# HGRN2 scan: intra-block score matmuls reworked from 128×128 products to 64-row, 64-column pieces

A Trainium2 kernel in Tile, reviewed for correctness before it was run.

## The reference

~~~python
import math
import jax, jax.numpy as jnp
from jax import lax
import numpy as np
D_MODEL = 1024
BATCH = 1
SEQ = 512
DEPTH = 2
DEC_BATCH = 1
DEC_SEQ = 256
PAST_LEN = 128
N_MIXERS = 3
D_FF = 2816
NORM_EPS = 1e-6
HG_HEADS = 8
HG_KDIM = D_MODEL // HG_HEADS
HG_VDIM = D_MODEL // HG_HEADS
HG_CHUNK = 64
SW_HEADS = 16
SW_KV_HEADS = 4
SW_HEAD_DIM = D_MODEL // SW_HEADS
SW_WINDOW = 128
SW_BLOCK = 128
ROPE_THETA = 500000.0
ROPE_DIMS = SW_HEAD_DIM // 4
GRID_W = 64
NA_HEADS = 16
NA_HEAD_DIM = D_MODEL // NA_HEADS
NA_MAX_ROWS = 8
NA_COLS = 16
NA_QCOLS = 16
NA_KSPAN = NA_QCOLS + NA_COLS
N_LAYERS_A = len(range(0, DEPTH, N_MIXERS))
N_LAYERS_B = len(range(1, DEPTH, N_MIXERS))
N_LAYERS_C = len(range(2, DEPTH, N_MIXERS))
kernel_name = "hybrid_hgrn2_swa_natten_macaron_encoder"
F32 = jnp.float32
def rmsnorm(x, g):
    xf = x.astype(F32)
    y = xf * lax.rsqrt(jnp.mean(xf * xf, axis=-1, keepdims=True) + NORM_EPS)
    return (y * g.astype(F32)).astype(x.dtype)
def swiglu_ffn(x, w1, w2):
    gate, up = jnp.split(x @ w1, 2, axis=-1)
    return (jax.nn.silu(gate) * up) @ w2
def gla_chunk_scan(q, k, v, logf):
    B, T, H, K = q.shape
    V = v.shape[-1]
    C = HG_CHUNK
    N = T // C
    def to_chunks(a):
        return jnp.moveaxis(a.reshape(B, N, C, H, a.shape[-1]), 1, 0)
    qc, kc, vc, fc = to_chunks(q), to_chunks(k), to_chunks(v), to_chunks(logf)
    incl = jnp.asarray(np.tril(np.ones((C, C), dtype=bool)))
    def step(S, inp):
        qi, ki, vi, fi = inp
        qf, kf, vf = qi.astype(F32), ki.astype(F32), vi.astype(F32)
        b = jnp.cumsum(fi.astype(F32), axis=1)
        o_inter = jnp.einsum('bchk,bhkv->bchv', qf * jnp.exp(b), S)
        rel = b[:, :, None] - b[:, None, :]
        rel = jnp.where(incl[None, :, :, None, None], rel, -jnp.inf)
        A = jnp.einsum('bthk,btshk,bshk->bhts', qf, jnp.exp(rel), kf)
        o_intra = jnp.einsum('bhts,bshv->bthv', A, vf)
        b_end = b[:, -1]
        k_dec = kf * jnp.exp(b_end[:, None] - b)
        S_new = jnp.exp(b_end)[..., None] * S + jnp.einsum('bchk,bchv->bhkv', k_dec, vf)
        return S_new, (o_inter + o_intra).astype(v.dtype)
    S0 = jnp.zeros((B, H, K, V), F32)
    _, o = lax.scan(step, S0, (qc, kc, vc, fc))
    return jnp.moveaxis(o, 0, 1).reshape(B, T, H, V)
def hgrn2_mixer(x, w_in, w_o, g_norm, lb):
    B, T, _ = x.shape
    H, K, V = HG_HEADS, HG_KDIM, HG_VDIM
    q, i, g, f_fw, f_bw = jnp.split(x @ w_in, 5, axis=-1)
    q = q.reshape(B, T, H, K)
    i = i.reshape(B, T, H, V)
    def gates(fpre, lbd):
        lbd = lbd.astype(F32)
        f = lbd + (1.0 - lbd) * jax.nn.sigmoid(fpre.astype(F32))
        logf = jnp.log(f).reshape(B, T, H, K)
        k = (1.0 - f).reshape(B, T, H, K).astype(x.dtype)
        return k, logf
    k_f, logf_f = gates(f_fw, lb[0])
    k_b, logf_b = gates(f_bw, lb[1])
    o_fwd = gla_chunk_scan(q, k_f, i, logf_f)
    rev = lambda a: jnp.flip(a, axis=1)
    o_bwd = rev(gla_chunk_scan(rev(q), rev(k_b), rev(i), rev(logf_b)))
    o = (o_fwd + o_bwd).astype(F32)
    o = o * lax.rsqrt(jnp.mean(o * o, axis=-1, keepdims=True) + NORM_EPS)
    o = o * g_norm.astype(F32).reshape(H, V)
    o = o.reshape(B, T, H * V).astype(x.dtype) * jax.nn.silu(g)
    return o @ w_o
def rope_partial(x):
    T = x.shape[1]
    half = ROPE_DIMS // 2
    inv = jnp.exp(-jnp.arange(half, dtype=F32) * (2.0 / ROPE_DIMS) * math.log(ROPE_THETA))
    ang = jnp.arange(T, dtype=F32)[:, None] * inv[None, :]
    cos = jnp.cos(ang)[None, :, None, :]
    sin = jnp.sin(ang)[None, :, None, :]
    xr = x[..., :ROPE_DIMS].astype(F32)
    x1, x2 = xr[..., :half], xr[..., half:]
    rot = jnp.concatenate([x1 * cos - x2 * sin, x2 * cos + x1 * sin], axis=-1)
    return jnp.concatenate([rot.astype(x.dtype), x[..., ROPE_DIMS:]], axis=-1)
def window_gqa_mixer(x, w_qkv, w_o, sinks):
    B, T, _ = x.shape
    Hq, Hk, d = SW_HEADS, SW_KV_HEADS, SW_HEAD_DIM
    G = Hq // Hk
    L = SW_BLOCK
    nb = T // L
    q, k, v = jnp.split(x @ w_qkv, [Hq * d, Hq * d + Hk * d], axis=-1)
    q = rope_partial(q.reshape(B, T, Hq, d))
    k = rope_partial(k.reshape(B, T, Hk, d))
    v = v.reshape(B, T, Hk, d)
    pad = ((0, 0), (L, L), (0, 0), (0, 0))
    kb = jnp.pad(k, pad).reshape(B, nb + 2, L, Hk, d)
    vb = jnp.pad(v, pad).reshape(B, nb + 2, L, Hk, d)
    kband = jnp.concatenate([kb[:, :-2], kb[:, 1:-1], kb[:, 2:]], axis=2)
    vband = jnp.concatenate([vb[:, :-2], vb[:, 1:-1], vb[:, 2:]], axis=2)
    qb = q.reshape(B, nb, L, Hk, G, d)
    s = jnp.einsum('bnqhgd,bnkhd->bnhgqk', qb, kband).astype(F32) * (d ** -0.5)
    qpos = np.arange(nb)[:, None, None] * L + np.arange(L)[None, :, None]
    kpos = (np.arange(nb)[:, None, None] - 1) * L + np.arange(3 * L)[None, None, :]
    mask = (np.abs(kpos - qpos) <= SW_WINDOW) & (kpos >= 0) & (kpos < T)
    s = jnp.where(jnp.asarray(mask)[None, :, None, None], s, -jnp.inf)
    sink = sinks.astype(F32).reshape(Hk, G)[None, None, :, :, None, None]
    m = jnp.maximum(jnp.max(s, axis=-1, keepdims=True), sink)
    p = jnp.exp(s - m)
    denom = jnp.sum(p, axis=-1, keepdims=True) + jnp.exp(sink - m)
    o = jnp.einsum('bnhgqk,bnkhd->bnqhgd', (p / denom).astype(v.dtype), vband)
    return o.reshape(B, T, Hq * d) @ w_o
def neighbourhood_mixer(x, w_qkv, w_o, rpb):
    B, T, _ = x.shape
    H, d = NA_HEADS, NA_HEAD_DIM
    rows = T // GRID_W
    kr = min(NA_MAX_ROWS, rows)
    q, k, v = jnp.split(x @ w_qkv, 3, axis=-1)
    qg = q.reshape(B, rows, GRID_W, H, d)
    kg = k.reshape(B, rows, GRID_W, H, d)
    vg = v.reshape(B, rows, GRID_W, H, d)
    nqb = GRID_W // NA_QCOLS
    col_start = np.clip(np.arange(nqb) * NA_QCOLS - NA_COLS // 2, 0, GRID_W - NA_KSPAN)
    col_idx = col_start[:, None] + np.arange(NA_KSPAN)[None, :]
    qcol = np.arange(nqb)[:, None] * NA_QCOLS + np.arange(NA_QCOLS)[None, :]
    cs = np.clip(qcol - NA_COLS // 2, 0, GRID_W - NA_COLS)
    kcol = col_idx[:, None, :]
    col_valid = (kcol >= cs[..., None]) & (kcol < cs[..., None] + NA_COLS)
    dc = np.clip(kcol - qcol[..., None], -(NA_COLS - 1), NA_COLS - 1) + NA_COLS - 1
    bias_c = rpb.astype(F32)[:, :, dc]
    bias_c = jnp.where(jnp.asarray(col_valid)[None, None], bias_c, -jnp.inf)
    scale = d ** -0.5
    def row_block(r):
        rs = jnp.clip(r - kr // 2, 0, rows - kr)
        k_rows = lax.dynamic_slice_in_dim(kg, rs, kr, axis=1)
        v_rows = lax.dynamic_slice_in_dim(vg, rs, kr, axis=1)
        k_blk = k_rows[:, :, col_idx]
        v_blk = v_rows[:, :, col_idx]
        q_row = lax.dynamic_index_in_dim(qg, r, axis=1, keepdims=False)
        q_row = q_row.reshape(B, nqb, NA_QCOLS, H, d)
        s = jnp.einsum('bjqhd,bajchd->bhjqac', q_row, k_blk).astype(F32) * scale
        dr = rs + jnp.arange(kr) - r + NA_MAX_ROWS - 1
        bias = jnp.transpose(bias_c[:, dr], (0, 2, 3, 1, 4))
        s = s + bias[None]
        shp = s.shape
        p = jax.nn.softmax(s.reshape(shp[:4] + (kr * NA_KSPAN,)), axis=-1).reshape(shp)
        o = jnp.einsum('bhjqac,bajchd->bjqhd', p.astype(v.dtype), v_blk)
        return o.reshape(B, GRID_W, H * d)
    o = lax.map(row_block, jnp.arange(rows))
    o = jnp.moveaxis(o, 0, 1).reshape(B, T, H * d)
    return o @ w_o
def run_trunk(x, norm_g, final_norm_g, ffn_w1, ffn_w2, hg_w_in, hg_w_o, hg_g_norm, lb_all,
              sw_w_qkv, sw_w_o, sw_sinks, na_w_qkv, na_w_o, na_rpb):
    ia = ib = ic = 0
    for li in range(DEPTH):
        x = x + 0.5 * swiglu_ffn(rmsnorm(x, norm_g[li, 0]), ffn_w1[li, 0], ffn_w2[li, 0])
        h = rmsnorm(x, norm_g[li, 1])
        kind = li % N_MIXERS
        if kind == 0:
            mix = hgrn2_mixer(h, hg_w_in[ia], hg_w_o[ia], hg_g_norm[ia], lb_all[:, li])
            ia += 1
        elif kind == 1:
            mix = window_gqa_mixer(h, sw_w_qkv[ib], sw_w_o[ib], sw_sinks[ib])
            ib += 1
        else:
            mix = neighbourhood_mixer(h, na_w_qkv[ic], na_w_o[ic], na_rpb[ic])
            ic += 1
        x = x + mix
        x = x + 0.5 * swiglu_ffn(rmsnorm(x, norm_g[li, 2]), ffn_w1[li, 1], ffn_w2[li, 1])
    return rmsnorm(x, final_norm_g)
def setup_inputs(seed: int = 0) -> dict:
    key = jax.random.key(seed)
    ks = jax.random.split(key, 20)
    D = D_MODEL
    nrm = lambda k, shape, s: jax.random.normal(k, shape, F32) * s
    return {
        "x_prompt": nrm(ks[0], (BATCH, SEQ, D), 1.0),
        "x_sample": nrm(ks[1], (DEC_BATCH, DEC_SEQ, D), 1.0),
        "norm_g": 1.0 + nrm(ks[2], (DEPTH, 3, D), 0.02),
        "final_norm_g": 1.0 + nrm(ks[3], (D,), 0.02),
        "ffn_w1": nrm(ks[4], (DEPTH, 2, D, 2 * D_FF), D ** -0.5),
        "ffn_w2": nrm(ks[5], (DEPTH, 2, D_FF, D), D_FF ** -0.5),
        "hg_w_in": nrm(ks[6], (N_LAYERS_A, D, 5 * D), D ** -0.5),
        "hg_w_o": nrm(ks[7], (N_LAYERS_A, HG_HEADS * HG_VDIM, D), (HG_HEADS * HG_VDIM) ** -0.5),
        "hg_g_norm": 1.0 + nrm(ks[8], (N_LAYERS_A, HG_HEADS * HG_VDIM), 0.02),
        "hg_lb": nrm(ks[9], (2, DEPTH, HG_HEADS * HG_KDIM), 0.5),
        "sw_w_qkv": nrm(ks[10], (N_LAYERS_B, D, (SW_HEADS + 2 * SW_KV_HEADS) * SW_HEAD_DIM), D ** -0.5),
        "sw_w_o": nrm(ks[11], (N_LAYERS_B, SW_HEADS * SW_HEAD_DIM, D), (SW_HEADS * SW_HEAD_DIM) ** -0.5),
        "sw_sinks": nrm(ks[12], (N_LAYERS_B, SW_HEADS), 0.5),
        "na_w_qkv": nrm(ks[13], (N_LAYERS_C, D, 3 * NA_HEADS * NA_HEAD_DIM), D ** -0.5),
        "na_w_o": nrm(ks[14], (N_LAYERS_C, NA_HEADS * NA_HEAD_DIM, D), (NA_HEADS * NA_HEAD_DIM) ** -0.5),
        "na_rpb": nrm(ks[15], (N_LAYERS_C, NA_HEADS, 2 * NA_MAX_ROWS - 1, 2 * NA_COLS - 1), 0.1),
    }
def reference(x_prompt, x_sample, norm_g, final_norm_g, ffn_w1, ffn_w2, hg_w_in, hg_w_o,
              hg_g_norm, hg_lb, sw_w_qkv, sw_w_o, sw_sinks, na_w_qkv, na_w_o, na_rpb):
    lb_sm = jax.nn.softmax(hg_lb.astype(F32), axis=1)
    lb_all = jnp.cumsum(lb_sm, axis=1) - lb_sm[:, :1]
    y_prompt = run_trunk(x_prompt, norm_g, final_norm_g, ffn_w1, ffn_w2, hg_w_in, hg_w_o,
                         hg_g_norm, lb_all, sw_w_qkv, sw_w_o, sw_sinks, na_w_qkv, na_w_o, na_rpb)
    y_sample = run_trunk(x_sample, norm_g, final_norm_g, ffn_w1, ffn_w2, hg_w_in, hg_w_o,
                         hg_g_norm, lb_all, sw_w_qkv, sw_w_o, sw_sinks, na_w_qkv, na_w_o, na_rpb)
    return (y_prompt, y_sample)
_drawn_inputs = setup_inputs
def setup_inputs(seed=0):
    import zlib
    import numpy as np
    out = dict(_drawn_inputs(seed))
    spreads = {}
    factors = {'final_norm_g': 27.012,
     'hg_g_norm': 50.97,
     'sw_sinks': 200.0,
     'sw_w_qkv': 5.433,
     'sw_w_o': 5.441}
    for name, (base, spread) in spreads.items():
        noise = np.random.default_rng([zlib.crc32(name.encode()), seed]).standard_normal(out[name].shape)
        drawn = base * np.exp(spread * noise) if base else spread * noise
        out[name] = __import__('jax').numpy.asarray(drawn.astype(out[name].dtype))
    for name, factor in factors.items():
        out[name] = (out[name] * factor).astype(out[name].dtype)
    return out
~~~

## The kernel before

This version passed the check below.

Parts that the change does not touch are left out, as marked.

~~~python
import itertools
import math
from contextlib import ExitStack, nullcontext
import concourse.bass as bass
import concourse.tile as tile
from concourse import mybir
from concourse._compat import with_exitstack
F32 = mybir.dt.float32
F32R = mybir.dt.float32r
U8 = mybir.dt.uint8
AF = mybir.ActivationFunctionType
ALU = mybir.AluOpType
AX = mybir.AxisListType
P = 128
D = 1024
DFF = 2816
NC = D // P
NF = DFF // P
TA, TB = 512, 256
T = TA + TB
NBLK = T // P
EPS = 1e-6
HEADS = 8
LEVELS = 7
KV = 4
GQ = 4
HD = 64
RD = 16
NEG = -3.0e38
SEQS = ((0, TA), (TA, TB))
H = T // 2
HB = H // P
PLAIN = 2
GROUPS = (NF - PLAIN) // 4
WBUFS = 8
RAWBUFS = 4
SLOTS = 21
RING = 1024
UP = ("p1", "p7", "p2", "p5", "p4", "p6", "p3")
DOWN = ("p1", "p2", "p5", "p4", "p7", "p6", "p3")
FACTOR = {"p1": "b00", "p2": "b10", "p3": "b11", "p4": "t4", "p5": "t1", "p6": "t2", "p7": "t3"}
class Trunk:
    def __init__(self, ctx, tc, consts):
        self.tc, self.nc = tc, tc.nc
        pool = lambda name, **kw: ctx.enter_context(tc.tile_pool(name=name, bufs=1, **kw))
# ... lines 46 to 49 left out
        self.sp = pool("stats")
        self.ap = pool("arena")
        self.pp = pool("psum", space=bass.MemoryType.PSUM)
        self.dp = pool("dram", space=bass.MemoryType.DRAM)
        self.uid = 0
        self.deferred = []
        self.queue, self.loaded, self.staged, self.held = [], [], {}, 0
        self.setup(consts)
    def name(self, s):
        self.uid += 1
        return f"{s}_{self.uid}"
    def ps(self, n=512):
        t = self.pp.tile([P, 512], F32, tag="ps", name=self.name("ps"), bufs=8)
        return t[:, :n]
    def tmp(self, n, dt=F32):
        tag, bufs, size = ("tA", 8, TA) if n > TB else ("tB", 2, TB)
        t = self.tp.tile([P, size], dt, tag=tag, name=self.name(tag), bufs=bufs)
        return t[:, :n]
    def big(self, shape, dt=F32):
        return self.ap.tile(shape, dt, tag="big", name=self.name("big"), bufs=SLOTS)
    def stat(self, n, bufs=16):
        t = self.sp.tile([P, 8], F32, tag="stat", name=self.name("stat"), bufs=bufs)
        return t[:, :n]
    def xt(self):
        return self.xp.tile([P, D], F32, tag="x", name=self.name("x"), bufs=NBLK)
    def pairs(self, tiles):
        return [[(t[:, 0, lo : lo + n], t[:, 1, lo : lo + n]) for t in tiles] for lo, n in SEQS]
    def setup(self, consts):
        nc, cp = self.nc, self.cp
        self.consts = consts
        ident, rows = consts[0], consts[4]
        self.eps = cp.tile([P, 1], F32, name="eps")
        nc.vector.memset(self.eps, EPS)
# ... lines 83 to 86 left out
        self.identr = cp.tile([P, P], F32R, name="ident_r")
        nc.vector.tensor_copy(self.identr, raw)
        self.ident = self.identr.bitcast(F32)
        n = sum(r.shape[0] for r in rows)
        cols = self.tmp(P)
        lo = 0
        for r in rows:
            nc.scalar.dma_start(cols[lo : lo + r.shape[0], :], r)
            lo += r.shape[0]
        pt = self.ps(n)
        nc.tensor.transpose(pt, cols[:n, :], self.ident[:n, :n])
        self.cols = cp.tile([P, n], F32, name="cols")
        nc.vector.tensor_copy(self.cols, pt)
    def load_tables(self):
        nc, cp = self.nc, self.cp
        sinks = self.consts[5]
        self.nsinks = cp.tile([P, KV * GQ], F32, name="nsinks")
# ... lines 104 to 121 left out
    def load_next(self):
        key, srcs, shape, how = self.queue.pop(0)
        raws = []
        for src in srcs:
            t = self.wp.tile([P, 1024], F32, tag="wr", name=self.name("wr"), bufs=RAWBUFS)
# ... lines 127 to 131 left out
        if len(raws) == 1:
            steps = self.plain_steps(key, raws[0], shape)
        else:
            steps = self.quad_steps(key, raws, srcs, how)
        self.loaded.append((len(raws), steps))
    def wtile(self):
        return self.wp.tile([P, 1024], F32R, tag="w", name=self.name("w"), bufs=WBUFS)
    def plain_steps(self, key, raw, shape):
        def go():
# ... lines 141 to 144 left out
            self.staged[key] = (hi, lo, 2)
        return [(2, go)]
    def quad_steps(self, key, raws, srcs, order):
        nc = self.nc
        flat = lambda t: t.rearrange("p a b -> p (a b)")
        up = len(raws) == 2
        if up:
            a11, a12, a21, a22 = (flat(t[:, h : h + 4, :]) for t in raws for h in (0, 4))
            three = [srcs[1].rearrange("(k p) c -> p k c", p=P)[:, :4, :]]
        else:
            a11, a12, a21, a22 = (flat(t) for t in raws)
            three = [srcs[2][:, i : i + 1, :] for i in range(2)]
        s3 = []
        for i, src in enumerate(three):
            t = self.wp.tile([P, 512], F32, tag="s3", name=self.name("s3"), bufs=2)
# ... lines 160 to 163 left out
        def split(name, srcs, eng=None):
            if up:
                w = self.wtile()
                hi, lo = w[:, :512], w[:, 512:]
            else:
                hi, lo = self.wtile(), self.wtile()
            n = srcs[0].shape[-1]
            for i, src in enumerate(srcs):
                h, l = (t[:, i * n : (i + 1) * n] for t in (hi, lo))
                nc.scalar.copy(h, src)
                (eng or nc.vector).tensor_sub(l, src, h.bitcast(F32))
            view = lambda t: t.rearrange("p (a b) -> p a b", a=4 if up else 2)
            self.staged[(*key, name)] = (view(hi), view(lo), 1 if up else 2)
        own = {"p1": [a11], "p2": [a12], "p3": [a12], "p4": [a22], "p5": [a21], "p6": [a11], "p7": s3}
        second = lambda: nc.vector.tensor_add(a11, a11, a21)
        fourth = lambda: nc.vector.tensor_add(a12, a12, a11)
        after = {"p1": second, "p2": fourth} if up else {"p7": second, "p6": fourth}
        def step(name):
            split(name, own[name], nc.gpsimd if up and name == "p5" else None)
            if name in after:
                after[name]()
        return [(1 if up else 2, lambda name=name: step(name)) for name in order]
    def stage_next(self):
        if not self.loaded:
# ... lines 188 to 196 left out
    def take(self, key):
        while key not in self.staged:
            self.stage_next()
        return self.staged[key][:2]
    def done(self, key):
        self.held -= self.staged.pop(key)[2]
        self.ahead()
    def ahead(self):
        while self.queue or self.loaded:
            if not self.loaded:
                self.load_next()
            if self.held + self.loaded[0][1][0][0] > WBUFS:
                return
            self.stage_next()
    def later(self, *steps):
# ... lines 212 to 215 left out
    def mm3(self, out, a, b, first, last):
        nc = self.nc
        nc.tensor.matmul(out, a[0], b[0], start=first, stop=False)
        nc.tensor.matmul(out, a[0], b[1], start=False, stop=False)
        nc.tensor.matmul(out, a[1], b[0], start=False, stop=last)
    def split(self, src, hi, lo):
        self.nc.scalar.copy(hi, src)
        self.nc.vector.tensor_sub(lo, src, hi.bitcast(F32))
    def load_x(self, srcs):
# ... lines 225 to 228 left out
        for b, src in enumerate(blocks):
            self.x[b] = self.xt()
            with self.tc.issue_after(last) if last else nullcontext():
                last = nc.sync.dma_start(self.x[b], src).ins
            if b == HB - 1:
# ... lines 234 to 238 left out
        for b in range(HB):
            with self.tc.issue_after(order) if order else nullcontext():
                order = self.norm_block(b)
        self.turn(0, 0, 0)
# ... lines 243 to 251 left out
    def norm_block(self, b):
# ... lines 253 to 258 left out
        self.xn[b] = xn
        return last
    def turn(self, half, part, row):
        nc = self.nc
        feeds_ffn = row % 3 != 1
        if half == 0 and part == 0:
            if feeds_ffn:
                self.ops = {}
                self.tn = {}
            else:
                self.h = [self.big([P, 2, T], F32R) for _ in range(NC)]
        for m in range(4 * part, 4 * part + 4):
            pt = self.ps(H)
            for i in range(HB):
                src = self.xn[HB * half + i][:, m * P : (m + 1) * P]
                nc.tensor.transpose(pt[:, i * P : (i + 1) * P], src, self.ident)
            g = self.cols[:, row * NC + m : row * NC + m + 1]
            if feeds_ffn:
                nc.scalar.activation(self.block(part, half, m % 4), pt, AF.Copy, scale=g)
                continue
            hi, lo = (self.h[m][:, i, half * H : (half + 1) * H] for i in range(2))
            nc.scalar.activation(hi, pt, AF.Copy, scale=g)
            nc.vector.scalar_tensor_tensor(lo, pt, g, hi.bitcast(F32), ALU.mult, ALU.subtract)
        if feeds_ffn:
            for kp in range(2):
                self.put(f"b{part}{half}", kp, self.tn[(part, half)][:, kp])
    def block(self, part, half, k):
        if (part, half) not in self.tn:
            self.tn[(part, half)] = self.big([P, 2, 2, H])
        return self.tn[(part, half)][:, k // 2, k % 2, :]
    def put(self, name, kp, src):
        t = self.ops[(name, kp)] = self.big([P, 2, 2, H], F32R)
        self.split(src, t[:, :, 0, :], t[:, :, 1, :])
    def operand(self, name, k):
        t = self.ops[(name, k // 2)]
        return t[:, k % 2, 0, :], t[:, k % 2, 1, :]
    def mix(self, b11, b12, b21, b22, put):
        sub = self.nc.vector.tensor_sub
# ... lines 297 to 309 left out
    def after_block(self, b, row):
        if row is None:
            self.final_block(b)
            return
        self.norm_block(b)
        if b % HB < HB - 1:
            return
        half = b // HB
        self.later(lambda: self.turn(half, 0, row), lambda: self.turn(half, 1, row))
        if half and row % 3 != 1:
            self.later(self.sums)
    def plan_ffn(self, tag, w1, w2):
        def up(i):
            gate, up = (w1[:, c * P : (c + 1) * P] for c in (i, NF + i))
            if i < PLAIN:
                self.plan((tag, i, 0), gate, (NC, P))
                self.plan((tag, i, 1), up, (NC, P))
            else:
                self.plan_quad((tag, i), (gate, up), (NC, P), UP)
        for g in range(GROUPS):
            for i in range(4 * g, 4 * g + 4):
                up(i)
            rows = w2[4 * g * P : (4 * g + 4) * P, :].rearrange("(a k p) c -> k p a c", p=P, k=2)
            srcs = [rows[k][:, :, c * 512 : (c + 1) * 512] for c in range(2) for k in range(2)]
            self.plan_quad((tag, "down", g), srcs, (2, 512), DOWN)
        for i in range(NF - 2, NF):
# ... lines 336 to 338 left out
    def up_plain(self, tag, j, half):
        pss = []
        for c in range(2):
            wh, wl = self.take((tag, j, c))
# ... lines 343 to 348 left out
            if half:
                self.done((tag, j, c))
            pss.append(ps)
        t = self.tmp(H)
        self.nc.scalar.activation(t, pss[0], AF.Silu)
        self.nc.vector.tensor_mul(t, t, pss[1])
        return t
    def product(self, key, name, src, ps, first, last):
        wh, wl = self.take((*key, name))
        for k in range(4):
            a, b = (wh[:, k, :], wl[:, k, :]), self.operand(src, k)
            for i, (x, y) in enumerate(((0, 0), (0, 1), (1, 0))):
                self.nc.tensor.matmul(
                    ps,
                    a[x],
                    b[y],
                    start=first and k == 0 and i == 0,
                    stop=k == 3 and i == 2,
                    skip_group_check=True,
                )
        self.done((*key, name))
    def up_pair(self, tag, j):
# ... lines 371 to 374 left out
        p = lambda name, ps, first, last: self.product(key, name, FACTOR[name], ps, first, last)
        p("p1", a, True, False)
        nc.scalar.copy(v, a)
        p("p7", c, True, False)
        nc.scalar.copy(w, c)
        p("p2", a, False, True)
        nc.scalar.activation(a, a, AF.Silu)
        p("p5", d, True, False)
        nc.vector.tensor_sub(w, w, d)
        p("p4", c, False, True)
        p("p6", b, True, True)
        nc.vector.tensor_sub(v, v, b)
        nc.vector.tensor_sub(t, c, v)
        nc.vector.tensor_mul(t, t, a)
        yield t
        nc.vector.tensor_sub(w, w, v)
        p("p3", d, False, True)
        nc.vector.tensor_add(v, v, d)
        self.last_act = nc.scalar.activation(v, v, AF.Silu).ins
        self.last_dve = nc.vector.tensor_mul(w, v, w).ins
        yield w
    def down_quad(self, tag, g, hid):
# ... lines 397 to 404 left out
        for name in DOWN:
            wh, wl = self.take((tag, "down", g, name))
            chain = {"p2": "p1", "p4": "p5", "p3": "p7"}.get(name, name)
            for i in range(HB):
                if name == chain:
                    banks[(chain, i)] = self.ps()
                ps = banks[(chain, i)]
                sl = slice(i * P, (i + 1) * P)
                for kp in range(2):
                    h = hid[FACTOR[name]]
                    a, w = (h[:, kp, 0, sl], h[:, kp, 1, sl]), (wh[:, kp, :], wl[:, kp, :])
                    for q, (x, y) in enumerate(((0, 0), (0, 1), (1, 0))):
                        nc.tensor.matmul(
                            ps,
                            a[x],
                            w[y],
                            start=name == chain and kp == 0 and q == 0,
                            stop=kp == 1 and q == 2,
                            skip_group_check=True,
                        )
                x22 = cols(HB + i, 1)
                dst = {"p2": cols(i, 0), "p4": cols(i, 1), "p3": cols(HB + i, 0)}.get(name, x22)
                self.add_x(dst, ps, -0.5 if name in ("p1", "p5") else 0.5)
            self.done((tag, "down", g, name))
        if g == GROUPS - 1:
# ... lines 430 to 433 left out
    def add_x(self, x, ps, c):
        if c == 1.0:
            self.nc.vector.tensor_add(x, ps, x)
        else:
            self.nc.vector.scalar_tensor_tensor(x, ps, c, x, ALU.mult, ALU.add)
    def ffn(self, tag, next_row):
# ... lines 440 to 478 left out
        def add(b, k, hid):
            sl = slice(b * P, (b + 1) * P)
            for c in range(2):
                wh, wl = self.take((tag, "last", c))
                if k == 0:
                    banks[(b, c)] = self.ps()
                w = wh[:, k, :], wl[:, k, :]
                self.mm3(banks[(b, c)], (hid[:, 0, sl], hid[:, 1, sl]), w, k == 0, k == 1)
                if b == NBLK - 1 and k:
                    self.done((tag, "last", c))
        for b in range(NBLK):
            for i, k in (((0, 0), (1, 0), (0, 1)), ((1, 1),))[b] if b < 2 else ((b, 0), (b, 1)):
                add(i, k, hids[k])
            for c in range(2):
                self.add_x(self.x[b][:, c * 512 : (c + 1) * 512], banks[(b, c)], 0.5)
            self.after_block(b, next_row)
            if b >= 4:
                self.run_later()
    def spill_x(self):
        self.spill = self.dp.tile([NBLK, P, D], F32, name=self.name("spill"))
        for b in range(NBLK):
            self.nc.scalar.dma_start(self.spill[b], self.x[b])
        self.x = [None] * NBLK
    def reload_x(self):
        for b in range(NBLK):
            self.x[b] = self.xt()
            self.nc.scalar.dma_start(self.x[b], self.spill[b])
    def plan_tok(self, tag, w, c0):
        for i in range(4):
            self.plan((tag, i), w[i * 256 : (i + 1) * 256, c0 : c0 + 512], (2, 512))
    def proj_tok(self, tag, evac):
        rest = None
        for gb in range(NBLK):
            s, b = (0, gb) if gb < 4 else (1, gb - 4)
            ps = self.ps()
            sl = slice(gb * P, (gb + 1) * P)
            for k in range(NC):
                key = (tag, k // 2)
                wh, wl = self.take(key)
                a, c = (self.h[k][:, 0, sl], self.h[k][:, 1, sl]), (wh[:, k % 2, :], wl[:, k % 2, :])
                self.mm3(ps, a, c, k == 0, k == NC - 1)
                if k == 5:
                    self.run_later()
                if k % 2:
                    if gb == NBLK - 1:
                        self.done(key)
                    if k < NC - 1:
                        yield
            if rest:
                rest()
            rest = evac(s, b, ps)
            if rest and gb == NBLK - 1:
                self.later(rest)
            yield
    @staticmethod
    def weave(main, feed, pieces, steps=LEVELS + 1):
        used = 0
        for i, _ in enumerate(main):
            while used * steps < (i + 1) * pieces:
                used += 1
                next(feed, None)
    @staticmethod
    def drain(it):
        for _ in it:
            pass
    def lower_bounds(self, row0):
        nc = self.nc
        a = self.cols[:, row0 : row0 + 32].rearrange("p (d l h) -> p d l h", d=2, l=2)
        buf = self.cp.tile([P, 6, 2, HEADS], F32, name="lb_buf")
        mx, e0, e1, den, lb, om = (buf[:, i] for i in range(6))
        a0, a1 = a[:, :, 0, :], a[:, :, 1, :]
        nc.vector.tensor_max(mx, a0, a1)
        nc.vector.tensor_sub(e0, a0, mx)
        nc.vector.tensor_sub(e1, a1, mx)
        nc.scalar.activation(buf[:, 1:3], buf[:, 1:3], AF.Exp)
        nc.vector.tensor_add(den, e0, e1)
        nc.vector.reciprocal(den, den)
        nc.vector.tensor_mul(e0, e0, den)
        nc.vector.tensor_sub(lb, e0, e0)
        nc.vector.tensor_scalar(om, lb, -1.0, 1.0, ALU.mult, ALU.add)
        self.lb, self.om_lb = lb, om
    def hgrn_proj(self, h, out):
        nc = self.nc
        qk = self.big([P, 2, T])
        qs, kd = qk[:, 0, :], qk[:, 1, :]
        f, q, k = (self.big([P, 2, T]) for _ in range(3))
        for c0, dst, func in ((0, qs, AF.Copy), (3, f[:, 1, :], AF.Sigmoid), (4, f[:, 0, :], AF.Sigmoid)):
            key = ("hgrn", h, c0)
            wh, wl = self.take(key)
            for s, (off, n) in enumerate(SEQS):
                ps = self.ps(n)
                for kk in range(NC):
                    b = tuple(self.h[kk][:, i, off : off + n] for i in range(2))
                    self.mm3(ps, (wh[:, kk, :], wl[:, kk, :]), b, kk == 0, kk == NC - 1)
                    if kk in ((1, 3, 5), (3,))[s]:
                        yield
                if s:
                    self.done(key)
                nc.scalar.activation(dst[:, off : off + n], ps, func)
                yield
        for d in range(2):
            fd, j = f[:, 1 - d, :], slice(h, h + 1)
            nc.vector.tensor_scalar(fd, fd, self.om_lb[:, d, j], self.lb[:, d, j], ALU.mult, ALU.add)
            nc.scalar.activation(k[:, d, :], fd, AF.Identity, bias=1.0, scale=-1.0)
            nc.vector.tensor_mul(q[:, 1 - d, :], qs, fd)
        nc.vector.tensor_add(kd, k[:, 0, :], k[:, 1, :])
        out.update(h=h, qs=qs, kd=kd, f=f, q=q, k=k)
    def halves(self, t, l, par, d):
        return t[:, d, :].rearrange("p (b g j) -> p b g j", g=2, j=1 << l)[:, :, par, :]
    def scan_scores(self, pss, lhs, rhs):
        nc = self.nc
        for b in range(NBLK):
            s, i = (0, b) if b < 4 else (1, b - 4)
            nc.tensor.matmul(pss[s][:, i * P : (i + 1) * P], lhs(b), rhs(b), start=True, stop=True)
    def hgrn_scan(self, hd, v):
        nc = self.nc
        h, qs, kd, f, q, k = (hd[n] for n in ("h", "qs", "kd", "f", "q", "k"))
        ka = self.big([P, 2, T])
        kop, A = ka[:, 0, :], ka[:, 1, :]
        totals = self.big([P, 2, T])
        blk = lambda t, b: t[:, b * P : (b + 1) * P]
        def put(level, pss):
            for s, (off, n) in enumerate(SEQS):
                dst = A[:, off : off + n]
                if level == 0:
                    nc.vector.tensor_copy(dst, pss[s])
                    continue
                nb = n // P
                m = self.masks[:, level, :].unsqueeze(1).to_broadcast([P, nb, P])
                r = lambda t: t.rearrange("p (b j) -> p b j", b=nb)
                nc.vector.copy_predicated(r(dst), m, r(pss[s]))
        tot, base = f, 0
        for l in range(LEVELS):
            c, J = T >> l, 1 << l
            kv = bass.AP(k.tensor, k.offset, [list(k.ap[0]), [2 * J, c // 2], [T + J, 2], [1, J]])
            nc.scalar.copy(kop.rearrange("p (b g j) -> p b g j", g=2, j=J), kv)
            def rhs(b):
                return bass.AP(
                    q.tensor, q.offset + b * P, [list(q.ap[0]), [2 * J, P // (2 * J)], [T + J, 2], [1, J]]
                )
            pss = [self.ps(n) for _, n in SEQS]
            self.scan_scores(pss, lambda b: blk(kop, b), rhs)
            put(l, pss)
            if l == 0:
                pss = [self.ps(n) for _, n in SEQS]
                self.scan_scores(pss, lambda b: blk(kd, b), lambda b: blk(qs, b))
                put(LEVELS, pss)
            part = [list(q.ap[0])]
            both = bass.AP(q.tensor, q.offset, part + [[T + J, 2], [2 * J, c // 2], [1, J]])
            t = bass.AP(tot.tensor, tot.offset + base + 1, [list(tot.ap[0]), [T - 1, 2], [2, c // 2], [0, J]])
            nc.vector.tensor_mul(both, both, t)
            for d in range(2):
                xv = self.halves(k, l, d, d)
                t = tot[:, 1 - d, base + 1 - d : base + c : 2].unsqueeze(2).to_broadcast([P, c // 2, J])
                nc.vector.tensor_mul(xv, xv, t)
            nbase = 0 if l == 0 else base + c
            nc.vector.tensor_mul(
                totals[:, :, nbase : nbase + c // 2], tot[:, :, base : base + c : 2], tot[:, :, base + 1 : base + c : 2]
            )
            tot, base = totals, nbase
            yield
        F, Bk = 1, 0
        order = ((0, 0), (0, 1), (0, 2), (0, 4), (1, 1), (1, 2), (1, 3), (1, 5))
        kT = self.big([P, 8, P])
        S = self.big([P, 8, P])
        for half in range(2):
            pt = self.ps()
            for i in range(4):
                d, b = order[half * 4 + i]
                nc.tensor.transpose(pt[:, i * P : (i + 1) * P], blk(k[:, d, :], b), self.ident)
            nc.scalar.copy(kT[:, half * 4 : half * 4 + 4, :], pt.rearrange("p (a b) -> p a b", a=4))
        vb = lambda b: v[b][:, h * P : (h + 1) * P]
        pds = []
        for half in range(2):
            pd = self.ps()
            for i in range(4):
                d, b = order[half * 4 + i]
                nc.tensor.matmul(pd[:, i * P : (i + 1) * P], kT[:, half * 4 + i, :], vb(b), start=True, stop=True)
            pds.append(pd)
        state = {}
        for d, steps in ((0, ((0, None), (1, 0), (2, 1), (4, None))), (1, ((3, None), (2, 3), (1, 2), (5, None)))):
            for b, prev in steps:
                i = order.index((d, b))
                ds = pds[d][:, (i % 4) * P : (i % 4 + 1) * P]
                if prev is None:
                    nc.scalar.copy(S[:, i, :], ds)
                else:
                    dec = totals[:, 1 - d, base + b : base + b + 1]
                    nc.vector.scalar_tensor_tensor(S[:, i, :], S[:, order.index((d, prev)), :], dec, ds, ALU.mult, ALU.add)
                state[(d, b)] = S[:, i, :]
        yield
        pos = [self.ps(n) for _, n in SEQS]
        for b in range(NBLK):
            s, i = (0, b) if b < 4 else (1, b - 4)
            o = pos[s][:, i * P : (i + 1) * P]
            terms = [(blk(A, b), vb(b))]
            if (0, b - 1) in state and b != 4:
                terms.append((blk(q[:, F, :], b), state[(0, b - 1)]))
            if (1, b + 1) in state and b != 3:
                terms.append((blk(q[:, Bk, :], b), state[(1, b + 1)]))
            for j, (l_, r_) in enumerate(terms):
                nc.tensor.matmul(o, l_, r_, start=(j == 0), stop=(j == len(terms) - 1))
        for s, (off, n) in enumerate(SEQS):
            nb = n // P
            sq = self.tmp(n)
            nc.scalar.square(sq, pos[s])
            for b in range(nb):
                nc.scalar.copy(vb(off // P + b), pos[s][:, b * P : (b + 1) * P])
            nc.vector.tensor_reduce(
                self.hss[:, h, off // P : off // P + nb], sq.rearrange("p (b j) -> p b j", b=nb), AX.X, ALU.add
            )
    def plan_hgrn(self, w_in, w_o):
        self.plan_tok("v0", w_in, D)
        for h in range(HEADS):
            for c in (0, 3, 4):
                lo = c * D + h * P
                self.plan(("hgrn", h, c), w_in[:, lo : lo + P], (NC, P))
            if h == 4:
                self.plan_tok("v1", w_in, D + 512)
        self.plan_tok("g0", w_in, 2 * D)
        self.plan_tok("g1", w_in, 2 * D + 512)
        self.plan_out("hg_o", w_o)
    def plan_out(self, tag, w_o):
        for half in range(2):
            for c in range(2):
                for i in range(2):
                    lo = half * 512 + i * 256
                    self.plan((tag, half, c, i), w_o[lo : lo + 256, c * 512 : (c + 1) * 512], (2, 512))
    def plan_swa(self, w_qkv, w_o):
        for tag, c in (("kv", D), ("q0", 0), ("q1", 512)):
            self.plan_tok(tag, w_qkv, c)
        self.plan_out("sw_o", w_o)
    def hgrn(self, lb_row, gn_row, next_row):
        nc = self.nc
        with self.tc.issue_after(self.last_act), self.tc.issue_after(self.last_dve):
            self.lower_bounds(lb_row)
        self.load_masks()
        self.later(self.spill_x)
        self.hss = self.cp.tile([P, HEADS, NBLK], F32, name="hss")
        vs = {}
        def put_v(half):
            def f(s, b, ps):
                gb = SEQS[s][0] // P + b
                if gb not in vs:
                    vs[gb] = self.xt()
                nc.scalar.copy(vs[gb][:, half * 512 : (half + 1) * 512], ps)
            return f
        self.drain(self.proj_tok("v0", put_v(0)))
        scan = lambda hd: self.hgrn_scan(hd, vs)
        heads = [{} for _ in range(HEADS)]
        def stream():
# ... lines 730 to 738 left out
        for h in range(HEADS - 1):
            self.weave(scan(heads[h]), feed, 18 + 24 * (h == 3) - (lead if h == HEADS - 2 else 0))
        self.drain(feed)
        rs = self.cp.tile([P, HEADS, NBLK], F32, name="hrs")
# ... lines 743 to 748 left out
        def put_g(half):
            us = {}
            def f(s, b, ps):
# ... lines 752 to 767 left out
                if b < nb - 1:
                    return
                def rest():
                    for i in range(4):
# ... lines 772 to 775 left out
                        for bb in range(nb):
                            nc.tensor.transpose(pt[:, bb * P : (bb + 1) * P], us[(s, bb)][:, i * P : (i + 1) * P], self.ident)
                        gn = self.cols[:, gn_row + h : gn_row + h + 1]
                        hi, lo = uT[h][:, 0, off : off + n], uT[h][:, 1, off : off + n]
                        nc.scalar.activation(hi, pt, AF.Copy, scale=gn)
                        nc.vector.scalar_tensor_tensor(lo, pt, gn, hi.bitcast(F32), ALU.mult, ALU.subtract)
                return rest
            return f
        g0 = self.proj_tok("g0", put_g(0))
        for _ in range(lead):
# ... lines 786 to 805 left out
    def transpose_r(self, dst, src):
        self.nc.tensor.transpose(dst.bitcast(F32R), src, self.identr)
    def swa(self, next_row):
        nc = self.nc
# ... lines 810 to 813 left out
        def put_kv(s, b, ps):
# ... lines 815 to 827 left out
            def rest():
                for g in range(KV):
# ... lines 830 to 832 left out
                    nc.scalar.copy(kT[g][:, :, gb * P : (gb + 1) * P], pt.rearrange("p (a b) -> p a b", a=2))
            return rest
        self.drain(self.proj_tok("kv", put_kv))
        qtok = {}
        def put_q(half):
            def f(s, b, ps):
                gb = SEQS[s][0] // P + b
                if half and gb % 3 == 0:
                    hold.append(self.big([P, 3, 512]))
                t = hold[gb // 3][:, gb % 3] if half else self.xt()[:, :512]
                self.rotate(ps, 512 // HD, b, t)
                for gg in range(2):
                    qtok[(s, b, half * 2 + gg)] = t[:, gg * 256 : (gg + 1) * 256]
            hold = []
            return f
        tiles = [None] * NC
        of = {}
        def units(gs):
            def alloc(g):
                if g not in of:
                    of[g] = self.big([P, 2, T])
                return of[g]
            for g in gs:
                for s, (off, n) in enumerate(SEQS):
# ... lines 857 to 881 left out
        extra.append((84, lambda: split_out((2,))))
        self.pipeline(list(units(range(KV))), extra)
        split_out((3,))
        self.drain(wo)
        self.drain(self.out_proj("sw_o", 1, tiles, next_row))
    def out_proj(self, tag, half, act, next_row):
        for c in range(2):
            for b in range(NBLK):
                ps = self.ps()
                sl = slice(b * P, (b + 1) * P)
                for i in range(4):
                    key = (tag, half, c, i // 2)
# ... lines 894 to 908 left out
    def final_block(self, b):
# ... lines 910 to 914 left out
        nc.vector.reciprocal(r, r)
        s, row = (0, b * P) if b * P < TA else (1, b * P - TA)
        width = 512 if b == NBLK - 1 else D
        for lo in range(0, D, width):
            sl = slice(lo, lo + width)
            nc.vector.scalar_tensor_tensor(y[:, sl], self.x[b][:, sl], r, self.g_final[:, sl], ALU.mult, ALU.mult)
            nc.sync.dma_start(outs[s][row : row + P, sl], y[:, sl])
# ... lines 922 to 925 left out
    def pipeline(self, units, extra):
        events = []
        def at(step, rank, *calls):
            events.append((step, rank, len(events), calls))
        for i, u in enumerate(units):
            t = 4 * i
            at(t - (3 if i else 5), 5, u.query)
            at(t - 2, 3.5, u.turn)
            for h in range(GQ):
                at(t + h // 2, 0, lambda u=u, h=h: u.scores(h))
            at(t + 2, 2, u.sink)
            for h in range(GQ):
                at(t + 1 + h // 2, 2, lambda u=u, h=h: u.exps(h))
            at(t + 2, 2, u.denominator)
            for j in range(u.nkb):
                at(t + 5 + j, 1, lambda u=u, j=j: u.probs(j))
                at(t + 7 + j, 4, lambda u=u, j=j: u.values(j))
            at(t + 6 + u.nkb, 4, u.finish)
        for step, call in extra:
            at(step, 3, call)
        for _, _, _, calls in sorted(events, key=lambda e: e[:3]):
            for c in calls:
                c()
class Unit:
    def __init__(self, k, s, b, g, q, kT, vv, of):
# ... lines 951 to 957 left out
        self.band = k.band[:, (self.k0 - b + 1) * P : (self.k1 - b + 1) * P]
        self.keys = slice(self.off + self.k0 * P, self.off + self.k1 * P)
        self.split = {}
    def query(self):
# ... lines 962 to 972 left out
    def scores(self, i):
# ... lines 974 to 978 left out
        qi = self.qT[:, i * P : (i + 1) * P]
        nc.tensor.matmul(ps, qi, self.kT[:, 0, self.keys], start=True, stop=False)
        nc.tensor.matmul(ps, qi, self.kT[:, 1, self.keys], start=False, stop=True)
        h = self.g * GQ + i
        nc.vector.tensor_tensor_reduce(
# ... lines 984 to 1009 left out
    def probs(self, j):
        k = self.k
        pt = k.ps()
        for i in range(GQ):
            k.nc.tensor.transpose(pt[:, i * P : (i + 1) * P], self.sc[:, i, j * P : (j + 1) * P], k.ident)
        hi, lo = k.tmp(512, F32R), k.tmp(512, F32R)
        k.split(pt, hi, lo)
        self.split[j] = (hi, lo)
    def values(self, j):
# ... lines 1019 to 1023 left out
        hi, lo = self.split[j]
        nc.tensor.matmul(self.po, v, hi, start=(j == 0), stop=False)
        nc.tensor.matmul(self.po, v, lo, start=False, stop=(j == self.nkb - 1))
    def finish(self):
        k, nc = self.k, self.k.nc
# ... lines 1029 to 1031 left out
        lo = self.off + self.b * P
        for par in range(2):
            r = lambda t: t.rearrange("p (c a q) -> p c a q", a=2, q=P)[:, :, par, :]
            nc.vector.tensor_add(of[par * HD : (par + 1) * HD, :, lo : lo + P], r(self.po[:HD, :]), r(low[:HD, :]))
@with_exitstack
def kernel_body(
# ... lines 1038 to 1058 left out
):
    rows = [
        norm_g.rearrange("l n (m p) -> (l n m) p", p=P),
        hg_lb.rearrange("d l (m p) -> (d l m) p", p=P),
# ... lines 1063 to 1065 left out
    gn_row = lb_row + 4 * NC
    k = Trunk(ctx, tc, (ident, masks, rope, band, rows, sw_sinks[0]))
    k.out_args = (final_norm_g, (y_prompt[0], y_sample[0]))
    k.plan_ffn("f0", ffn_w1[0, 0], ffn_w2[0, 0])
# ... lines 1070 to 1081 left out
def _shape_constants():
# ... lines 1083 to 1100 left out
    band[:, 2 * P :] = np.where(j <= i, 0.0, NEG)
    return {"ident": ident, "masks": masks, "rope": rope, "band": band}
_INS = [
    "x_prompt",
# ... lines 1105 to 1117 left out
_OUTS = [((1, TA, D), "float32"), ((1, TB, D), "float32")]
def kernel(**inputs):
# ... lines 1120 to 1123 left out
    from concourse.bass_utils import run_bass_kernel_spmd as _run
    nc = _bacc.Bacc("TRN2", target_bir_lowering=False, num_devices=1, dynamic_dma_scratch_size=RING)
    arrays, args = {}, []
    given = {name: _np.ascontiguousarray(inputs[name]) for name in _INS}
    given.update(_shape_constants())
    for name, a in given.items():
        arrays[f"in_{name}_dram"] = a
        args.append(nc.dram_tensor(f"in_{name}_dram", a.shape, _mybir.dt.from_np(a.dtype), kind="ExternalInput").ap())
    for i, (shape, dtype) in enumerate(_OUTS):
        dt = _mybir.dt.from_np(_np.dtype(dtype))
        args.append(nc.dram_tensor(f"out_{i}_dram", shape, dt, kind="ExternalOutput").ap())
# ... lines 1135 to 1137 left out
    got = tuple(r.results[0][f"out_{i}_dram"] for i in range(len(_OUTS)))
    return got
~~~

## The change

At scan levels 0 to 5 and for the diagonal term, the useful scores of a 128-token block lie inside its two 64×64 diagonal squares. At level 6 they lie in the two off-diagonal squares. The change issues one 64-column matmul per useful square, with `cross` choosing the off-diagonal pair, so each block streams half as many output columns in each matmul and computes no unused square. The masks in `put` go on selecting the elements that enter `A`, so the final scores should be the same.

~~~diff
--- before.py
+++ after.py
@@ -584,13 +584,16 @@
         nc.vector.tensor_add(kd, k[:, 0, :], k[:, 1, :])
         out.update(h=h, qs=qs, kd=kd, f=f, q=q, k=k)
     def halves(self, t, l, par, d):
         return t[:, d, :].rearrange("p (b g j) -> p b g j", g=2, j=1 << l)[:, :, par, :]
-    def scan_scores(self, pss, lhs, rhs):
+    def scan_scores(self, pss, lhs, rhs, cross):
         nc = self.nc
         for b in range(NBLK):
             s, i = (0, b) if b < 4 else (1, b - 4)
-            nc.tensor.matmul(pss[s][:, i * P : (i + 1) * P], lhs(b), rhs(b), start=True, stop=True)
+            for par in range(2):
+                rows = slice(par * 64, (par + 1) * 64)
+                col = i * P + (1 - par if cross else par) * 64
+                nc.tensor.matmul(pss[s][rows, col : col + 64], lhs(b)[:, rows], rhs(b, par), start=True, stop=True)
     def hgrn_scan(self, hd, v):
         nc = self.nc
         h, qs, kd, f, q, k = (hd[n] for n in ("h", "qs", "kd", "f", "q", "k"))
         ka = self.big([P, 2, T])
@@ -611,18 +614,21 @@
         for l in range(LEVELS):
             c, J = T >> l, 1 << l
             kv = bass.AP(k.tensor, k.offset, [list(k.ap[0]), [2 * J, c // 2], [T + J, 2], [1, J]])
             nc.scalar.copy(kop.rearrange("p (b g j) -> p b g j", g=2, j=J), kv)
-            def rhs(b):
-                return bass.AP(
-                    q.tensor, q.offset + b * P, [list(q.ap[0]), [2 * J, P // (2 * J)], [T + J, 2], [1, J]]
-                )
+            def rhs(b, par):
+                part = list(q.ap[0])
+                if J == 64:
+                    return bass.AP(q.tensor, q.offset + b * P + (0 if par else T + J), [part, [1, J]])
+                at = q.offset + b * P + par * 64
+                return bass.AP(q.tensor, at, [part, [2 * J, 64 // (2 * J)], [T + J, 2], [1, J]])
             pss = [self.ps(n) for _, n in SEQS]
-            self.scan_scores(pss, lambda b: blk(kop, b), rhs)
+            self.scan_scores(pss, lambda b: blk(kop, b), rhs, J == 64)
             put(l, pss)
             if l == 0:
                 pss = [self.ps(n) for _, n in SEQS]
-                self.scan_scores(pss, lambda b: blk(kd, b), lambda b: blk(qs, b))
+                own = lambda b, par: qs[:, b * P + par * 64 : b * P + (par + 1) * 64]
+                self.scan_scores(pss, lambda b: blk(kd, b), own, False)
                 put(LEVELS, pss)
             part = [list(q.ap[0])]
             both = bass.AP(q.tensor, q.offset, part + [[T + J, 2], [2 * J, c // 2], [1, J]])
             t = bass.AP(tot.tensor, tot.offset + base + 1, [list(tot.ap[0]), [T - 1, 2], [2, c // 2], [0, J]])
~~~

## The check

The check is the build for the chip, then a run in the instruction-level simulator with its race detector on. The run must end, and the outputs must be finite and agree with the reference within bounds. The ways it can end:

A. it passes
B. a data race: two accesses to the same memory (SBUF, PSUM or DRAM) that nothing orders, a PSUM bank conflict among them
C. a semaphore race: a wait that different increments can meet, or an increment or clear that is not ordered with a wait and can change what the wait sees
D. deadlock or hang: instructions wait on each other for ever, whether the build finds the cycle, the simulator stops, or the run times out
E. NaN or inf turns up in an output or on the way
F. wrong values: finite, but they differ from the reference by more than the check allows
G. a read of memory that was never written or still holds another tile's data, or an access out of bounds
H. the build refuses the kernel: no space, an operand or instruction that the hardware rules do not allow, or a check of the builder such as low-precision accumulation
I. the chip stops the program with an error

## The review, before the run

**Write coverage of the score banks (highest risk).** `scan_scores` used to fill all of `pss[s][:, i*P:(i+1)*P]`. It now writes `pss[s][rows, col : col + 64]` for two values of `par`.
- At level 0 `cross` is False. Block i gets rows 0–63 × columns 0–63 and rows 64–127 × columns 64–127.
- Rows 0–63 × columns 64–127 and rows 64–127 × columns 0–63 get no write.
- For the 512-column tile that is 4 × 2 × 64 × 64 = 32,768 of 65,536 elements. For the 256-column tile it is 16,384 of 32,768.

**Readers of those banks.** `put` is unchanged. At level 0 it runs `nc.vector.tensor_copy(dst, pss[s])` over all 128 partitions and all n columns, so it reads the unwritten half.
- `self.ps()` draws from tag `ps` with `bufs=8`. By the first scan those banks have been through the FFN, the norm transposes, `v0` and the head's projections.
- The unwritten squares therefore still hold bytes of an earlier PSUM tile. Nothing clears them: there is no memset, and `start=True` clears written-bits, not data, as the Trainium skill's PSUM page states.
- The simulator refuses such a read, and the first head's level 0 reaches it.

**The later levels have the same shape.** `nc.vector.copy_predicated(r(dst), m, r(pss[s]))` names the whole tile as its data operand. The mask limits what is stored, not what the operand spans. Levels 1 to 5 and the `LEVELS` term leave the off-diagonal squares unwritten, and level 6 leaves the diagonal ones unwritten.

**Would the values be right if the read were allowed?** Probably. The stale squares copied into `A` at level 0 are those that level 6 should replace, since its pairs cross the 64 boundary in both directions. The mask table is not shown, but the earlier version relied on the same coverage. Wrong values are thus a less likely first failure than the read itself.

**Operand addresses.**
- For J < 64, `at = q.offset + b*P + par*64` with counts `64 // (2*J)`, 2 and J gives 64 columns. It is the par half of the former pattern. J = 32 gives count 1.
- For J = 64 the old pattern had columns 0–63 from `q[0]` at `b*P` and columns 64–127 from offset `T + J`. The new code writes column 64 for par 0 from `T + J`, and column 0 for par 1 from offset 0. These match.
- `own` slices `qs` by the same halves, and `lhs(b)[:, rows]` gives K=128, M=64. All are in bounds.

**Matmul legality.** Outputs start at partition 0 or 64, which are permitted column-tile starts, and each stays within one bank. The fp32 operands with M=64 at partition 64 are a small build risk.

**Written-bits.** Each `start=True` clears bits for the bank over the 64 rows it writes. Every square is one complete matmul with `stop=True` and nothing accumulates, so later clears lose no sum.

**Ordering.** Tile orders the matmuls before the vector reads, and orders slot reuse after the old tile's accesses. `kop` is rewritten each level by `nc.scalar.copy`, and its dependencies on the matmuls are tracked. The in-place `tensor_mul` on `both` still follows the matmuls that read `q`. There are no manual semaphores.

**Slots.** The number of `ps` tiles per level is unchanged: two, plus two more at level 0. No new deadlock pressure appears.

**Numerics.** K stays 128 and each kept element is the same fp32 product.

**Least trusted place:** the unchanged full-tile `tensor_copy(dst, pss[s])` in `put`, now fed by a half-written bank.

Chances: A 5%, B 2%, C 0%, D 1%, E 3%, F 2%, G 82%, H 4%, I 1%.

Forecast: G.

## The result

The version read memory that it had not written, or went out of bounds.

~~~text
RuntimeError: Attempt to read data for psum tensor ps_743_5154 (id: 207) accessed memory that's potentially conflicting with
  - ps_703_4885 (line 62, id: 199)
~~~

## The repair

A later version passed the same check. Against the failing version:

~~~diff
--- before.py
+++ after.py
@@ -579,62 +579,58 @@
         for d in range(2):
             fd, j = f[:, 1 - d, :], slice(h, h + 1)
             nc.vector.tensor_scalar(fd, fd, self.om_lb[:, d, j], self.lb[:, d, j], ALU.mult, ALU.add)
             nc.scalar.activation(k[:, d, :], fd, AF.Identity, bias=1.0, scale=-1.0)
             nc.vector.tensor_mul(q[:, 1 - d, :], qs, fd)
         nc.vector.tensor_add(kd, k[:, 0, :], k[:, 1, :])
         out.update(h=h, qs=qs, kd=kd, f=f, q=q, k=k)
     def halves(self, t, l, par, d):
         return t[:, d, :].rearrange("p (b g j) -> p b g j", g=2, j=1 << l)[:, :, par, :]
-    def scan_scores(self, pss, lhs, rhs, cross):
-        nc = self.nc
+    def scan_scores(self, lhs, rhs):
+        ps = self.ps(NBLK * 64)
         for b in range(NBLK):
-            s, i = (0, b) if b < 4 else (1, b - 4)
             for par in range(2):
                 rows = slice(par * 64, (par + 1) * 64)
-                col = i * P + (1 - par if cross else par) * 64
-                nc.tensor.matmul(pss[s][rows, col : col + 64], lhs(b)[:, rows], rhs(b, par), start=True, stop=True)
+                self.nc.tensor.matmul(ps[rows, b * 64 : (b + 1) * 64], lhs(b)[:, rows], rhs(b, par), start=True, stop=True)
+        return ps
     def hgrn_scan(self, hd, v):
         nc = self.nc
         h, qs, kd, f, q, k = (hd[n] for n in ("h", "qs", "kd", "f", "q", "k"))
         ka = self.big([P, 2, T])
         kop, A = ka[:, 0, :], ka[:, 1, :]
         totals = self.big([P, 2, T])
         blk = lambda t, b: t[:, b * P : (b + 1) * P]
-        def put(level, pss):
-            for s, (off, n) in enumerate(SEQS):
-                dst = A[:, off : off + n]
-                if level == 0:
-                    nc.vector.tensor_copy(dst, pss[s])
+        def put(level, ps):
+            for par in range(2):
+                rows = slice(par * 64, (par + 1) * 64)
+                c = 1 - par if level == LEVELS - 1 else par
+                dst = A.rearrange("p (b c j) -> p b c j", c=2, j=64)[rows, :, c, :]
+                src = ps[rows, :].rearrange("p (b j) -> p b j", j=64)
+                if level in (0, LEVELS - 1):
+                    nc.vector.tensor_copy(dst, src)
                     continue
-                nb = n // P
-                m = self.masks[:, level, :].unsqueeze(1).to_broadcast([P, nb, P])
-                r = lambda t: t.rearrange("p (b j) -> p b j", b=nb)
-                nc.vector.copy_predicated(r(dst), m, r(pss[s]))
+                m = self.masks[rows, level, c * 64 : (c + 1) * 64].unsqueeze(1).to_broadcast([64, NBLK, 64])
+                nc.vector.copy_predicated(dst, m, src)
         tot, base = f, 0
         for l in range(LEVELS):
             c, J = T >> l, 1 << l
             kv = bass.AP(k.tensor, k.offset, [list(k.ap[0]), [2 * J, c // 2], [T + J, 2], [1, J]])
             nc.scalar.copy(kop.rearrange("p (b g j) -> p b g j", g=2, j=J), kv)
             def rhs(b, par):
                 part = list(q.ap[0])
                 if J == 64:
                     return bass.AP(q.tensor, q.offset + b * P + (0 if par else T + J), [part, [1, J]])
                 at = q.offset + b * P + par * 64
                 return bass.AP(q.tensor, at, [part, [2 * J, 64 // (2 * J)], [T + J, 2], [1, J]])
-            pss = [self.ps(n) for _, n in SEQS]
-            self.scan_scores(pss, lambda b: blk(kop, b), rhs, J == 64)
-            put(l, pss)
+            put(l, self.scan_scores(lambda b: blk(kop, b), rhs))
             if l == 0:
-                pss = [self.ps(n) for _, n in SEQS]
                 own = lambda b, par: qs[:, b * P + par * 64 : b * P + (par + 1) * 64]
-                self.scan_scores(pss, lambda b: blk(kd, b), own, False)
-                put(LEVELS, pss)
+                put(LEVELS, self.scan_scores(lambda b: blk(kd, b), own))
             part = [list(q.ap[0])]
             both = bass.AP(q.tensor, q.offset, part + [[T + J, 2], [2 * J, c // 2], [1, J]])
             t = bass.AP(tot.tensor, tot.offset + base + 1, [list(tot.ap[0]), [T - 1, 2], [2, c // 2], [0, J]])
             nc.vector.tensor_mul(both, both, t)
             for d in range(2):
                 xv = self.halves(k, l, d, d)
                 t = tot[:, 1 - d, base + 1 - d : base + c : 2].unsqueeze(2).to_broadcast([P, c // 2, J])
                 nc.vector.tensor_mul(xv, xv, t)
             nbase = 0 if l == 0 else base + c
~~~

## Which parts matter

Each of these was run through the same check:

- the repair without its part at lines 603 to 612 (from `def put(level, pss):`) of the failing version: was refused by the build ("AssertionError: tensor_copy partition size mismatch: AP[0] has 128 partitions, AP[1] has 384 partitions /   line 741, in hgrn: self.weave(scan(heads[h]), feed, 18 + 24 * (h == 3) - (lead if h == HEADS - 2 else 0)) /   line 536, in weave: for i, _ in enumerate(main):")

## Why

**The fault.** The changed `scan_scores` writes only half of each score block, while the unchanged `put` still reads whole blocks. Its new line is `nc.tensor.matmul(pss[s][rows, col : col + 64], lhs(b)[:, rows], rhs(b, par), start=True, stop=True)`. For one block and `cross` False it fills two squares:
- rows 0–63 × columns 0–63;
- rows 64–127 × columns 64–127.

That is 8,192 of 16,384 elements. With `cross` True it fills the other two squares. No call fills all four, so the 512-column tile receives 32,768 of 65,536 elements and the 256-column tile 16,384 of 32,768.

At level 0, `put` runs `nc.vector.tensor_copy(dst, pss[s])` on all 128 partitions and all `n` columns. Before the change each block was one 128×128 product, so this read was covered.

**How the message arises.** `ps()` gives every score tile one of eight slots: `tag="ps", name=self.name("ps"), bufs=8`. The unwritten squares of a new tile still belong to the slot's former tile, and the simulator refuses that read. The message names `ps_743_5154` (id 207) as the tile being read and `ps_703_4885` (id 199) as the tile whose bytes are in the way. Counting from the gap marker, line 62 is the `self.pp.tile` line in `ps`. The ids differ by eight, which agrees with eight slots if ids count tiles of that tag; nothing shown says that they do.

**What the repair does.** Two parts work together.
- `scan_scores` now takes one tile, `ps = self.ps(NBLK * 64)`, which is 384 columns. Block `b` owns strip `b * 64 : (b + 1) * 64`. `par` 0 writes rows 0–63 of the strip and `par` 1 writes rows 64–127. Over six blocks every element of the 128×384 region is written.
- `put` reads `ps[rows, :]` and places each half in the square of `A` that it belongs to, with `c = 1 - par if level == LEVELS - 1 else par`.

`if level in (0, LEVELS - 1)` completes the cure. Level 0 no longer touches the off-diagonal squares of `A`, so level 6 must be their first write. It now copies them whole instead of through a mask. Levels 1 to 5 and the `LEVELS` term keep their masks, cut to the square in use.

This removes the cause: no byte is read that the same tile's matmuls did not write. It does not hide the read behind a memset.

**What the run of parts decides.** Without the new `put`, the build refuses the kernel: `AP[0] has 128 partitions, AP[1] has 384 partitions`. The old `put` indexes `pss[s]` as a list, but it now receives a single tile, so the index falls on that tile's rows. This shows that the new `scan_scores` needs the new `put`; the reverse was not run. It does not test either one against the stale read.

**Not involved.** `rhs` and `own` are unchanged. The `cross` argument disappears only because placement moved into `put`. Using one tile per call instead of two is a saving that follows from the packing. A smaller repair would keep the two tiles and make `put` read only the written squares, with a full copy at level 6 (not run).

**Not settled.** The message does not name the reading instruction, head or level. In code order the level 0 `tensor_copy` is the first such read. Whether the masked `copy_predicated` over a half-written tile would also be refused is not shown by the run.

## On a chip

Probably only the checker objects, though this was not run on a chip. The Trainium skill's PSUM page says that bytes a `first_mm` matmul does not write keep their old data and stay readable by VectorE, so level 0 would copy stale numbers into the off-diagonal squares of `A`. Level 6 should then replace them, an inference from the code and from the passing repair's full copy of those squares at level 6, since the mask table is not printed.

## The review in hindsight

The review was right in letter and cause. The deciding step was to compare the area written with the area read: it listed the two squares per block, counted 32,768 of 65,536 elements, and set that against the unchanged `nc.vector.tensor_copy(dst, pss[s])`. It then asked what the unwritten half holds, and answered from `bufs=8` that the banks already carry earlier tiles. That chose G.

It also kept apart the question of whether the values would be right if the read were allowed, so the plausible point that level 6 replaces those squares later did not turn into a forecast of a pass.

Its claim that the later `copy_predicated` reads have "the same shape" was not tested, because the run stopped at its first refused read. Nothing rested on it, and there is no real flaw.

## What to carry to other kernels

When a change makes a producer write fewer elements of a tile, list every reader of that tile and compare the areas, including readers that the change leaves alone. A later mask that discards the unwritten part does not make an earlier full-tile copy legal in the simulator. PSUM from a rotating pool can hold an earlier tile's bytes, and `start=True` clears written-bits, not data. Here, packing the useful pieces into a dense tile and reading exactly those pieces removed the read of unwritten bytes; after such a change, check that each region of the destination still gets a full first write before it is read.
